# A change to a kernel

A Trainium2 kernel in Tile. Each change is traced through the code before it is run; then its result is given, and at the end why.

## The inputs

From the reference program:

~~~python
D_MODEL = 1024
BATCH = 1
SEQ = 1024
DEPTH = 1
HEAD_DIM = 64
SSM_WIDTH = 3 * D_MODEL // 8
FFT_WIDTH = D_MODEL // 4
ATT_WIDTH = D_MODEL - SSM_WIDTH - FFT_WIDTH
SSM_GROUP = 16
SSM_GROUPS = SSM_WIDTH // SSM_GROUP
SSM_STATE = 64
FFT_HEADS = FFT_WIDTH // HEAD_DIM
N_Q_HEADS = ATT_WIDTH // HEAD_DIM
N_KV_HEADS = 2
GQA_GROUP = N_Q_HEADS // N_KV_HEADS
KV_WIDTH = N_KV_HEADS * HEAD_DIM
IN_WIDTH = SSM_WIDTH + FFT_WIDTH + ATT_WIDTH + 2 * KV_WIDTH
WINDOW = 128
BLOCK = 128
KV_SPAN = 3 * BLOCK
D_FF = ((8 * D_MODEL // 3 + 255) // 256) * 256
DT_MIN = 1e-3
DT_MAX = 1e-1
RMS_EPS = 1e-6
NEG_INF = -1e30
N_ATT_HEADS = 8
ATT_HEAD_DIM = 64
ATT_WIDTH_2 = N_ATT_HEADS * ATT_HEAD_DIM
KV_LATENT = 128
IDX_HEADS = 4
IDX_DIM = 64
TOPK_MAX = 256
Q_BLOCK = 128
N_MLP_GROUPS = 8
MLP_GROUP_DIM = 64
MLP_WIDTH = N_MLP_GROUPS * MLP_GROUP_DIM
CHUNK = 128
MIX_WIDTH = ATT_WIDTH_2 + MLP_WIDTH
D_FF_2 = 2816
DEEPNORM_ALPHA = float((2 * DEPTH) ** 0.25)
LN_EPS = 1e-5
def setup_inputs(seed=0):
    out = dict(first_inputs(seed))
    for name, value in second_inputs(seed + 1).items():
        if name != "x":
            out[name + "_2"] = value
    return out
def setup_inputs(seed=0):
    import zlib
    import numpy as np
    out = dict(_drawn_inputs(seed))
    spreads = {}
    factors = {'lam_re': 6.665, 'kv_norm_g_2': 2.704}
    for name, (base, spread) in spreads.items():
        noise = np.random.default_rng([zlib.crc32(name.encode()), seed]).standard_normal(out[name].shape)
        drawn = base * np.exp(spread * noise) if base else spread * noise
        out[name] = __import__('jax').numpy.asarray(drawn.astype(out[name].dtype))
    for name, factor in factors.items():
        out[name] = (out[name] * factor).astype(out[name].dtype)
    return out
~~~

## The kernel

This version passes the check below. Parts that the changes do not touch are left out, as marked.

~~~python
from contextlib import ExitStack, contextmanager
import numpy as np
import concourse.bass as bass
import concourse.tile as tile
from concourse import mybir
F32 = mybir.dt.float32
F32R = mybir.dt.float32r
I32 = mybir.dt.int32
AF = mybir.ActivationFunctionType
OP = mybir.AluOpType
AX = mybir.AxisListType.X
S = 1024
D = 1024
KT = 8
NF = 22
FF = 2816
ALPHA = float(2.0 ** 0.25)
LN_EPS = 1e-5
RMS_EPS = 1e-6
LAG = 2
TOPK_ORDER = [7, 3, 2, 6, 5, 4]
class Kern:
    def __init__(self, tc, A, C, out, ctx):
        self.tc, self.nc, self.A, self.C, self.out = tc, tc.nc, A, C, out
        self.later = []
        self.cst = ctx.enter_context(tc.tile_pool(name="cst", bufs=1))
        self.xt = ctx.enter_context(tc.tile_pool(name="xt", bufs=1))
        self.accp = ctx.enter_context(tc.tile_pool(name="accp", bufs=1))
        self.dram = ctx.enter_context(tc.tile_pool(name="dram", bufs=1, space=bass.MemoryType.DRAM))
        self.psA = ctx.enter_context(tc.tile_pool(name="psA", bufs=2, space=bass.MemoryType.PSUM))
        self.psB = ctx.enter_context(tc.tile_pool(name="psB", bufs=4, space=bass.MemoryType.PSUM))
        self.xh = self.xt.tile([128, KT, S], F32R, name="xh")
        self.xl = self.xt.tile([128, KT, S], F32R, name="xl")
        self.acc = self.accp.tile([128, 8, 1024], F32, name="acc")
        self.ident = self.cst.tile([128, 128], F32, name="ident")
        self.nc.sync.dma_start(out=self.ident, in_=C["ident"])
    @contextmanager
    def weights(self, raws, parts, raws_first=False):
        with self.tc.tile_pool(name="wp", bufs=1, reuse_waits="tile", side="right") as self.wp:
            self.n_raw, self.n_part = raws, parts
            if raws_first:
                self.raw([128, 2048])
            self.part(0, [128, 1024])
            self.part(1, [128, 1024])
            yield
    def bankA(self, shape, dt=F32):
        return self.psA.tile(shape, dt, name="bA", tag="bA")
    def bankB(self, shape, dt=F32):
        return self.psB.tile(shape, dt, name="bB", tag="bB")
    def copy(self, out, in_, scale=None):
        if scale is None:
            self.nc.scalar.activation(out=out, in_=in_, func=AF.Copy)
        else:
            self.nc.scalar.activation(out=out, in_=in_, func=AF.Copy, scale=scale)
    def tt(self, out, a, b, op):
        self.nc.vector.tensor_tensor(out=out, in0=a, in1=b, op=op)
    def ts(self, out, a, s1, op0, s2=None, op1=None):
        if op1 is None:
            self.nc.vector.tensor_scalar(out=out, in0=a, scalar1=s1, scalar2=None, op0=op0)
        else:
            self.nc.vector.tensor_scalar(out=out, in0=a, scalar1=s1, scalar2=s2, op0=op0, op1=op1)
    def stt(self, out, a, s, b, op0, op1):
        self.nc.vector.scalar_tensor_tensor(out=out, in0=a, scalar=s, in1=b, op0=op0, op1=op1)
    def split(self, hi, lo, src):
        self.copy(hi, src)
        self.tt(lo, src, hi.bitcast(F32), OP.subtract)
    def mm3(self, out, wh, wl, xh, xl, start, stop):
        mm = self.nc.tensor.matmul
        mm(out, lhsT=wh, rhs=xh, start=start, stop=False)
        mm(out, lhsT=wh, rhs=xl, start=False, stop=False)
        mm(out, lhsT=wl, rhs=xh, start=False, stop=stop)
    def acc_tile(self, t, n=None):
        a = self.acc[:, t, :]
        return a if n is None else a.rearrange("p (n d) -> p n d", n=n)
    def raw(self, shape):
        return self.wp.tile(list(shape), F32, name="wr", tag="wr", bufs=self.n_raw)
    def load_cols(self, w, c0, n=256, eng=None):
        r = self.raw([128, KT, n])
        (eng or self.nc.sync).dma_start(out=r, in_=w[:, c0:c0 + n].rearrange("(k p) c -> p k c", p=128))
        return r
    def load_rows(self, w, r0, n=2):
        r = self.raw([128, n, 1024])
        self.nc.sync.dma_start(out=r, in_=w[r0:r0 + n * 128, :].rearrange("(k p) c -> p k c", p=128))
        return r
    def wsplit(self, src, shape):
        h, l = self.parts(shape)
        with self.tc.high_priority():
            self.split(h, l, src)
        return h, l
    def part(self, i, shape, dt=F32):
        return self.wp.tile(list(shape), dt, name="wpart", tag=("wh", "wl")[i], bufs=self.n_part)
    def parts(self, shape):
        return self.part(0, shape, F32R), self.part(1, shape, F32R)
    def rsqrt(self, pool, v, n, tag, y=None):
        if y is None:
            y = pool.tile([128, n], F32, name="rs_y", tag=tag + "y", bufs=2)
        t = pool.tile([128, n], F32, name="rs_t", tag=tag + "t", bufs=2)
        self.ts(t.bitcast(I32), v.bitcast(I32), 1, OP.logical_shift_right)
        self.ts(y.bitcast(I32), t.bitcast(I32), -1.0, OP.mult, float(0x5f3759df), OP.add)
        z = pool.tile([128, n], F32, name="rs_z", tag=tag + "z", bufs=2)
# ... lines 101 to 110 left out
    def down(self, gs, ws, first, after, tiles=range(8)):
        nc, acc = self.nc, self.acc
        for t in tiles:
            tk = slice(t * 128, (t + 1) * 128)
            for half in range(2):
                cols = slice(half * 512, half * 512 + 512)
                ps = self.bankB([128, 512])
                for j in range(2):
                    (gh, gl), (h, l) = gs[j], ws[j]
                    nc.tensor.matmul(ps, lhsT=gh[:, tk], rhs=h[:, cols], start=j == 0, stop=False)
                    nc.tensor.matmul(ps, lhsT=gh[:, tk], rhs=l[:, cols], start=False, stop=False)
                    nc.tensor.matmul(ps, lhsT=gl[:, tk], rhs=h[:, cols], start=False, stop=j == 1)
                if first:
                    self.copy(acc[:, t, cols], ps)
# ... lines 125 to 129 left out
    def flush(self, t):
        while self.later and self.later[0][0] <= t:
            self.later.pop(0)[1]()
    def ffn(self, up, loads, w2, first, after, cut, early=None):
        def w2s(rd):
            return [self.wsplit(rd[:, j, :], [128, 1024]) for j in range(2)]
# ... lines 136 to 167 left out
    def gparts(self, pool):
        return (pool.tile([128, S], F32R, name="gh", tag="gh", bufs=3),
                pool.tile([128, S], F32R, name="gl", tag="gl", bufs=3))
    def hf(self, pool):
        return pool.tile([128, 2, 256], F32, name="hf", tag="hf", bufs=2)
    def t4(self, pool, bufs):
        return pool.tile([128, 1024], F32, name="t4", tag="t4", bufs=bufs)
    def swiglu(self, w1, w3, w2, ln, last, spill=None, early=None):
        tc, nc = self.tc, self.nc
        xh, xl = self.xh, self.xl
        with tc.tile_pool(name="ff", bufs=1, reuse_waits="tile") as pool:
            def up(f, r1, r3):
# ... lines 180 to 182 left out
                def step(half):
                    if not us:
                        us.extend(self.wsplit(r[:, :, j * 128:(j + 1) * 128], [128, KT, 128]) for r in (r1, r3))
                    cols = slice(half * 512, half * 512 + 512)
                    ps = self.bankA([128, 2, 512])
                    for i, (h, l) in enumerate(us):
# ... lines 189 to 202 left out
    def ln_rows(self, ln, scale=1.0):
        rows = self.raw([128, 2, 1024])
        for i in range(2):
            self.nc.gpsimd.dma_start(out=rows[:, i, :], in_=self.A[ln[i]].to_broadcast([128, 1024]))
        if scale != 1.0:
            self.copy(rows, rows, scale=scale)
        return rows[:, 0, :], rows[:, 1, :]
    def ln_apply(self, out, t, g, b, stats):
        z = self.acc[:, t, :]
        self.stt(out, z, stats[0][:, t, 0:1], g, OP.subtract, OP.mult)
        self.stt(out, out, stats[1][:, t:t + 1], b, OP.mult, OP.add)
    def ln_tail(self, pool, ln, eps, last, bufs=5):
        nc, acc = self.nc, self.acc
        gb = []
        mv = self.cst.tile([128, 8, 2], F32, name="mv", tag="mv", bufs=2)
        rstd = self.cst.tile([128, 8], F32, name="rstd", tag="rstd", bufs=2)
        self.stats = (mv, rstd)
        def after(t):
            st = pool.tile([128, 2, 6], F32, name="bst", tag="bst", bufs=2)
# ... lines 222 to 228 left out
            v = pool.tile([128, 2], F32, name="lnv", tag="lnv", bufs=2)
# ... lines 230 to 245 left out
    def vectors(self, parts, eng, pool):
        m = sum(k for _, k in parts)
        name = parts[0][0]
        cols = self.cst.tile([128, m], F32, name="cols_" + name)
        rows = pool.tile([m, 128], F32, name="rows_" + name)
# ... lines 251 to 258 left out
    def small_vectors(self):
        self.ones = self.cst.tile([128, 128], F32, name="ones")
        self.nc.vector.memset(self.ones, 1.0)
        self.col_at = {}
        self.vectors([("c", 8), ("g_pre_mix", 8), ("b_ada", 48)], self.nc.sync, self.cst)
    def col(self, name, k, n=1):
        return self.col_at[name][:, k:k + n]
    def mod_load(self, j, k, r, n=2, eng=None):
        (eng or self.nc.gpsimd).dma_start(out=r, in_=self.A["w_ada"][0, k * 128:(k + n) * 128, j * 1024:(j + 1) * 1024]
                               .rearrange("(k p) c -> p k c", p=128))
    def mod_add(self, a, r, k):
        for i in range(2):
            cc = self.col("c", k + i)
            if k + i == 0:
                self.ts(a, r[:, i, :], cc, OP.mult)
            else:
                self.stt(a, r[:, i, :], cc, a, OP.mult, OP.add)
    def mod_sum(self, j, out, a):
        ps = self.bankB([128, 8])
        for m in range(8):
            self.nc.tensor.matmul(ps[:, m:m + 1], lhsT=a[:, m * 128:(m + 1) * 128], rhs=self.ones[:, 0:1],
                                  start=True, stop=True)
        self.tt(out, ps, self.col("b_ada", 8 * j, 8), OP.add)
    def mod_steps(self, j, a, tile, eng=None):
        for k in range(0, KT, 2):
            r = tile()
            self.mod_load(j, k, r, 2, eng or self.nc.sync)
            self.mod_add(a, r, k)
            yield
    def mod_first(self, sh, sc, pool):
# ... lines 289 to 297 left out
        for k in range(0, KT, 2):
            r1.append(pool.tile([128, 2, 1024], F32, name="wa", tag="wa", bufs=2))
            self.mod_load(1, k, r1[-1])
        yield
        a = pool.tile([128, 1024], F32, name="moda")
        cb = pool.tile([128, 8, 128], F32, name="modc")
# ... lines 304 to 322 left out
    def mod_row(self, g, gain, pool, name):
        self.tt(g, g, self.col(gain, 0, 8), OP.mult)
        ps = self.bankB([8, 128])
        self.nc.tensor.transpose(ps, g, self.ident)
        r = pool.tile([8, 128], F32, name="mrow", tag="mrow", bufs=2)
        self.copy(r, ps)
        d = self.dram.tile([1, 1024], F32, name=name)
        self.nc.gpsimd.dma_start(out=d.rearrange("o (r p) -> (o r) p", p=128), in_=r)
        return d
    def to_xt(self, xs, pair, xh, xl, pool, scale=None, bias=None, n=KT, at=0):
        nc = self.nc
        tk = slice(pair * 256, pair * 256 + 256)
# ... lines 335 to 349 left out
    def sumsq(self, out, x, junk):
        self.nc.scalar.activation(out=junk, in_=x, func=AF.Square, accum_out=out)
    def ssm_params(self, pool, tp):
        nc, A, tc = self.nc, self.A, self.tc
        tt, ts, stt = self.tt, self.ts, self.stt
        N = 24
        self.Bb = pool.tile([128, 2, N, 16], F32, name="Bb")
        self.PC = pool.tile([128, 2, N, 9], F32, name="PC")
        self.PB = pool.tile([128, 2, N, 8], F32, name="PB")
        self.Ta = pool.tile([128, 2, N, 16], F32, name="Ta")
        self.Tb = pool.tile([128, 2, N, 8], F32, name="Tb")
        self.rho = pool.tile([128, N], F32, name="rho")
        self.Ct = pool.tile([128, 3, 12, 16], F32, name="Ct")
        self.dsk = pool.tile([32, 12, 16], F32, name="dsk")
        n_t = [0]
        def tmp(dt=F32, shape=(128, N)):
            n_t[0] += 1
            return tp.tile(list(shape), dt, name=f"sp{n_t[0]}")
# ... lines 368 to 390 left out
        if True:
# ... lines 392 to 401 left out
            MAGIC = 12582912.0
# ... lines 403 to 459 left out
            PW = tmp(shape=(128, 2, N, 9))
# ... lines 461 to 465 left out
            def cmul(o, a, b, u, v):
                tt(u, a, b[0], OP.mult)
                tt(v, a[:, ::-1], b[1], OP.mult)
                tt(o[:, 0], u[:, 0], v[:, 0], OP.subtract)
                tt(o[:, 1], u[:, 1], v[:, 1], OP.add)
            def grow(T, at, m, b):
                cmul(T[:, :, :, at + m:at + 2 * m], T[:, :, :, at:at + m],
                     tuple(z[:, None, :, None].to_broadcast([128, 2, N, m]) for z in b), ub[:, :, :, :m],
                     vb[:, :, :, :m])
# ... lines 475 to 531 left out
    def ssm_input(self, b, ps, up):
        up = up.rearrange("p (s c) -> p s c", s=8)
        self.copy(up, ps.rearrange("p (c s) -> p s c", s=8)[:, ::-1, :])
        Ud = self.dram.tile([8, 16, 8, 128], F32, name=f"Ud{b}")
        self.nc.gpsimd.dma_start(out=Ud.rearrange("g c s k -> (g c) s k"), in_=up)
        return Ud
    def ssm(self, b, Ud, pool, yT):
        nc, tt = self.nc, self.tt
        q0, n0 = 4 * b, 8 * b
        n8 = slice(n0, n0 + 8)
        def T(shape, tag):
            return pool.tile(shape, F32, name=tag, tag=tag)
# ... lines 544 to 570 left out
        WC = T([128, 2, 2, 4, 9, 16], "WC")
        BD = Tz.rearrange("p a b -> p (a b)")[:, 0:512].rearrange("p (r n c) -> p r n c", r=2, n=8)
# ... lines 573 to 576 left out
        for d in range(2):
# ... lines 578 to 583 left out
            tt(w2, Ci, Pi, OP.mult)
            tt(WC[:, d, 0], WC[:, d, 0], w2, OP.subtract)
            tt(WC[:, d, 1], Cn, Pi, OP.mult)
            tt(w2, Ci, Pr, OP.mult)
            tt(WC[:, d, 1], WC[:, d, 1], w2, OP.subtract)
        G = T([32, 4, 15, 16], "Gy")
        for qq in range(0, 4, 2):
            ps = self.bankB([32, 2, 2, 8, 16])
            for i in range(2):
                q = qq + i
                for d in (1, 0):
                    sl = slice(1, 9) if d == 1 else slice(0, 8)
                    for ri in range(2):
                        nc.tensor.matmul(ps[:, i, d].rearrange("p s c -> p (s c)"), lhsT=BD[:, ri, 4 * d + q, :],
# ... lines 598 to 605 left out
        Gd = self.dram.tile([4, 2, 16, 240], F32, name=f"Gd{b}")
# ... lines 607 to 610 left out
        RI = T([128, 2, 8, 128], "RI")
        R, I = RI[:, 0], RI[:, 1]
        for d in range(2):
            s = slice(4 * d, 4 * d + 4)
            ps = [self.bankB([128, 4, 128]) for _ in range(2)]
            for ri in range(2):
# ... lines 617 to 621 left out
            co, si = cosT[:, s, :], sinT[:, s, :]
            sub, add = (OP.add, OP.subtract) if d == 0 else (OP.subtract, OP.add)
            tt(R[:, s, :], ps[0], co, OP.mult)
            tt(w, ps[1], si, OP.mult)
# ... lines 626 to 637 left out
        SS = T([128, 2, 8, 129], "WS")
        Sr, Si = SS[:, 0], SS[:, 1]
        for d in range(2):
            s = slice(4 * d, 4 * d + 4)
            w = T([128, 4, 128], "tmp")
            co, si = cosT[:, s, :], sinT[:, s, :]
            o = slice(1, 129) if d == 0 else slice(0, 128)
            z = 0 if d == 0 else 128
            sub, add = (OP.subtract, OP.add) if d == 0 else (OP.add, OP.subtract)
            nc.gpsimd.memset(SS[:, :, s, z:z + 1], 0.0)
            tt(Sr[:, s, o], R[:, s, :], co, OP.mult)
# ... lines 649 to 654 left out
        for gp in range(2):
            ps = self.bankB([128, 4, 8, 16])
            h = gp * 64
            for q in range(4):
                out = ps[:, q].rearrange("p t c -> p (t c)")
                nc.tensor.matmul(out, lhsT=U[:, 2 * q + gp, :], rhs=Tz[:, 2 * q + gp, :], start=True, stop=False)
                for d in range(2):
                    o = slice(0, 128) if d == 0 else slice(1, 129)
                    e = slice(1, 9) if d == 0 else slice(0, 8)
                    for ri, X in ((0, Sr), (1, Si)):
                        nc.tensor.matmul(out, lhsT=X[h:h + 64, 4 * d + q, o],
                                         rhs=WC[h:h + 64, d, ri, q, e, :].rearrange("p t c -> p (t c)"),
                                         start=False, stop=d == 1 and ri == 1)
            nc.scalar.activation(out=y[:, :, gp::2, :].rearrange("p t g c -> p g t c"), in_=ps,
                                 func=AF.Gelu_apprx_tanh)
        yv = yT.rearrange("p (c t) -> p c t", t=8)
        for t0 in (0, 4):
# ... lines 672 to 674 left out
            self.copy(yv[:, :, t0:t0 + 4], ps.rearrange("p t c -> p c t"))
    def ssm_glu(self, yT, ch, cl, wg, m):
        nc = self.nc
        ps = self.bankA([128, 2, 512])
        for h in range(2):
            for k in range(3):
                nc.tensor.matmul(ps[:, h, :], lhsT=wg[:, k, m * 128:(m + 1) * 128], rhs=yT[k][:, h * 512:(h + 1) * 512],
                                 start=k == 0, stop=k == 2)
        sg = self.part(0, [128, 1024])
        nc.scalar.activation(out=sg, in_=self.flat(ps), func=AF.Sigmoid)
        self.tt(sg, sg, yT[m], OP.mult)
        self.split(ch[:, m, :], cl[:, m, :], sg)
    def fft_weights(self, pool, tp):
        nc, C = self.nc, self.C
        self.cw = cw = pool.tile([128, 2, 2, 128], F32, name="cw")
        self.alt = pool.tile([128, 2], F32, name="alt")
        nc.gpsimd.dma_start(out=self.alt, in_=C["alt"])
        self.mid = pool.tile([128, 2, 2], F32, name="mid")
        nc.gpsimd.memset(cw, 0.0)
        wf = tp.tile([128, 2, 64], F32, name="wf")
        nc.gpsimd.dma_start(out=wf, in_=self.A["w_fft"][0].rearrange("(a h) d e -> (h d) a e", h=2))
        ph = tp.tile([128, 2, 128], F32, name="ph")
# ... lines 697 to 701 left out
        for h in range(2):
            r = slice(h * 64, h * 64 + 64)
            self.copy(cw[r, :, :, r], ps[r])
    def fft(self, fT, ch, cl):
        nc, C, tt = self.nc, self.C, self.tt
        cw = self.cw
# ... lines 708 to 713 left out
        for p in range(2):
            tt(fe[:, p, 1:512], fT[p][:, 1:512], fT[p][:, 1023:512:-1], OP.add)
            tt(fo[:, p, 1:512], fT[p][:, 1:512], fT[p][:, 1023:512:-1], OP.subtract)
            self.copy(fe[:, p, 0:1], fT[p][:, 0:1])
        nc.gpsimd.memset(fo[:, :, 0:1], 0.0)
# ... lines 719 to 736 left out
        for p in range(2):
            c = slice(p * 128, (p + 1) * 128)
            yb, ym = self.bankA([128, 2, 512]), self.bankB([128, 2])
            for j in range(4):
# ... lines 741 to 744 left out
            for i in range(2):
                nc.scalar.activation(out=y[:, i:512:2], in_=yb[:, 0, i::2], func=AF.Identity, bias=mid[:, p, i:i + 1])
            tt(y[:, 1023:512:-1], y[:, 1:512], yb[:, 1, 1:512], OP.add)
            tt(y[:, 0:512], y[:, 0:512], yb[:, 1, :], OP.subtract)
            nc.scalar.activation(out=y[:, 512:513], in_=ym[:, 0:1], func=AF.Identity, bias=mid[:, p, 0:1])
            self.split(ch[:, 3 + p, :], cl[:, 3 + p, :], y)
        yield
    def window(self, qT, kz, v, ch, cl, pool, tile, between, fill):
        nc, A, C = self.nc, self.A, self.C
        ba = pool.tile([128, 6, 384], F32, name="ba")
        nc.sync.dma_start(out=ba, in_=C["wbias"])
        sink = pool.tile([128, 6], F32, name="sink")
        nc.sync.dma_start(out=sink, in_=A["sink"].to_broadcast([128, 6]))
        kbs = [[m for m in (n - 1, n, n + 1) if 0 <= m < 8] for n in range(8)]
        Ps, sts = {}, {}
        def scores(n, hs):
            kb = kbs[n]
            W = 128 * len(kb)
            off = (kb[0] - n + 1) * 128
            if n not in Ps:
                Ps[n] = tile()
                sts[n] = pool.tile([128, 5, 6], F32, name="st", tag="st", bufs=3)
            for h in hs:
                kv, j = divmod(h, 3)
                ps = self.bankB([128, 384])
                nc.tensor.matmul(ps[:, :W], lhsT=qT[j][:, n * 128:(n + 1) * 128],
                                 rhs=kz[kv][:, kb[0] * 128:kb[0] * 128 + W], start=True, stop=True)
                nc.vector.tensor_tensor_reduce(out=Ps[n][:, h, :W], in0=ps[:, :W], in1=ba[:, h, off:off + W], scale=1.0,
                                               scalar=sink[:, h:h + 1], op0=OP.add, op1=OP.max,
                                               accum_out=sts[n][:, 0, h:h + 1])
        def exps(n):
            P, st, W = Ps[n], sts[n], 128 * len(kbs[n])
            self.ts(st[:, 1, :], st[:, 0, :], -1.0, OP.mult)
            self.tt(st[:, 2, :], sink, st[:, 0, :], OP.subtract)
            for h in range(6):
                p = P[:, h, :W]
                nc.scalar.activation(out=p, in_=p, func=AF.Exp, bias=st[:, 1, h:h + 1], accum_out=st[:, 3, h:h + 1])
            nc.scalar.activation(out=st[:, 2, :], in_=st[:, 2, :], func=AF.Exp)
        def norm(n):
            P, st, W = Ps[n], sts[n], 128 * len(kbs[n])
            self.tt(st[:, 3, :], st[:, 3, :], st[:, 2, :], OP.add)
            nc.vector.reciprocal(out=st[:, 4, :], in_=st[:, 3, :])
            for h in range(6):
                p = P[:, h, :W]
                self.ts(p, p, st[:, 4, h:h + 1], OP.mult)
        between[0]()
        between[1]()
        scores(0, range(6))
        exps(0)
        between[2]()
        norm(0)
        scores(1, range(6))
        exps(1)
        next(fill, None)
        norm(1)
        for n in range(8):
            P, kb, N = Ps[n], kbs[n], n + 2
            po = self.bankB([128, 3, 128])
            PTs = {}
            def turn(i):
                if i >= len(kb):
                    return
                pt = self.bankA([128, 6, 128])
                for h in range(6):
                    nc.tensor.transpose(pt[:, h, :], P[:, h, i * 128:(i + 1) * 128], self.ident)
                PTs[i] = pool.tile([128, 6, 128], F32, name="PT", tag="PT", bufs=3)
                self.copy(PTs[i], pt)
            def out(i):
                if i >= len(kb):
                    return
                for kv in range(2):
                    r = slice(kv * 64, kv * 64 + 64)
                    nc.tensor.matmul(po[r].rearrange("p j q -> p (j q)"), lhsT=v[:, kb[i], r],
                                     rhs=PTs[i][:, 3 * kv:3 * kv + 3, :].rearrange("p j q -> p (j q)"),
                                     start=i == 0, stop=i == len(kb) - 1)
            def ahead(a):
                if N < 8:
                    scores(N, (a, a + 1))
            turn(0)
            ahead(0)
            turn(1)
            out(0)
            ahead(2)
            turn(2)
            out(1)
            ahead(4)
            out(2)
            if N < 8:
                exps(N)
            tk = slice(n * 128, (n + 1) * 128)
            self.split(ch[:, 5:8, tk], cl[:, 5:8, tk], po)
            next(fill, None)
            if N < 8:
                norm(N)
    def proj(self, unit, xh, xl):
        h, l = unit
        ps = self.bankA([128, 2, 512])
        for half in range(2):
            c = slice(half * 512, half * 512 + 512)
            for k in range(KT):
                self.mm3(ps[:, half, :], h[:, k, :], l[:, k, :], xh[:, k, c], xl[:, k, c], k == 0, k == KT - 1)
        return ps
    def flat(self, ps):
        return ps.rearrange("p a n -> p (a n)")
    def first(self, gs, sh, pool):
# ... lines 850 to 855 left out
        mods = self.mod_first(sh, gs, pool)
        next(mods)
        def compute():
            next(mods)
            for p in range(2):
                self.first_norm([self.acc_tile(4 * p + t) for t in range(4)], pool,
                                [self.bankA([128, 1024]) for _ in range(4)])
            next(mods)
            self.stt(gs, gs, 1.0, self.col("g_pre_mix", 0, 8), OP.add, OP.mult)
            for h in range(2):
                for k in range(0, KT, 2):
                    for p in (2 * h, 2 * h + 1):
                        self.to_xt([self.acc_tile(2 * p + t)[:, k * 128:] for t in range(2)], p, xh, xl, pool,
                                   gs[:, k:], sh[:, k:], 2, k)
        return compute
    def mixer1(self):
# ... lines 872 to 874 left out
        f8 = lambda name: cst.tile([128, 8], F32, name=name)
        gs, sh, self.gs_f, self.sh_f = f8("gs_m"), f8("sh_m"), f8("gs_f"), f8("sh_f")
        with tc.tile_pool(name="py", bufs=1, reuse_waits="tile") as py:
            yT = [py.tile([128, 1024], F32, name=f"yT{b}") for b in range(3)]
            with self.weights(2, 2):
                with tc.tile_pool(name="fp", bufs=1, reuse_waits="tile") as fp:
                    with tc.tile_pool(name="p1", bufs=1, reuse_waits="tile") as pp:
                        with tc.tile_pool(name="sp", bufs=1, reuse_waits="tile") as sp:
                            with tc.tile_pool(name="n1", bufs=1, reuse_waits="tile") as pool:
                                params = self.ssm_params(pp, sp)
                                next(params)
                                self.small_vectors()
                                compute = self.first(gs, sh, pool)
                                wu = [self.load_cols(w, 0, 256, nc.gpsimd), self.load_cols(w, 256, 128, nc.gpsimd)]
                                next(params)
                                next(params)
                                compute()
                                next(params)
                                next(params)
                            self.fft_weights(fp, sp)
                            self.vectors([("g_post_mix", 8), ("g_pre_ffn", 8), ("g_post_ffn", 8), ("ln1_g_2", 8),
                                          ("ln1_b_2", 8), ("ln2_g_2", 8), ("ln2_b_2", 8)], nc.gpsimd, sp)
                        def unit(r, j):
                            return self.flat(self.proj(self.wsplit(r[:, :, j * 128:(j + 1) * 128], [128, KT, 128]), xh, xl))
# ... lines 899 to 901 left out
                        with tc.tile_pool(name="ssm", bufs=1, reuse_waits="tile") as pool:
                            for b in range(3):
                                self.ssm(b, Ud[b], pool, yT[b])
                            ch, cl = xh, xl
                            kz = [self.acc_tile(3), self.acc_tile(4)]
                            fT = [self.acc_tile(5), self.acc_tile(6)]
# ... lines 908 to 914 left out
                            for i in range(2):
                                a, z = slice(i * 64, i * 64 + 64), slice(64 - i * 64, 128 - i * 64)
                                self.copy(kz[i][a], ps[a])
                                nc.gpsimd.memset(kz[i][z], 0.0)
# ... lines 919 to 925 left out
                            for j in (1, 2, 0):
                                h, l = self.parts([128, KT, 128])
                                with tc.high_priority():
                                    for i, rr in enumerate((ra, rb)):
                                        c = slice(i * 64, i * 64 + 64)
                                        self.split(h[:, :, c], l[:, :, c], rr[:, :, j * 64:j * 64 + 64])
                                self.copy(qT[j], self.flat(self.proj((h, l), xh, xl)), scale=0.125)
                            fft = self.fft(fT, ch, cl)
                    with tc.tile_pool(name="att", bufs=1, reuse_waits="tile") as pool:
                        ma = [pool.tile([128, 1024], F32, name=f"ma{j}") for j in range(3)]
                        pts = [pool.tile([128, 6, 128], F32, name="PT", tag="PT", bufs=3) for _ in range(3)]
                        def probs():
                            return pool.tile([128, 6, 384], F32, name="P", tag="P", bufs=3)
                        def fill():
                            for j in (1, 2):
                                yield from self.mod_steps(2 + j, ma[j], lambda: self.raw([128, 2, 1024]))
                        E = mybir.EngineType
                        with tc.manual_schedule(engines={E.DVE, E.PE, E.Activation}):
                            next(fft)
                            for _ in self.mod_steps(2, ma[0], lambda: probs().rearrange("p h k -> p (h k)")[:, :2048]
                                                    .rearrange("p (a c) -> p a c", a=2), nc.gpsimd):
                                pass
                            next(fft)
                            wg = pool.tile([128, 3, 384], F32, name="wg")
                            nc.sync.dma_start(out=wg, in_=A["w_glu"][0].rearrange("(k p) c -> p k c", p=128))
                            self.window(qT, kz, v, ch, cl, pool, probs,
                                        [lambda m=m: self.ssm_glu(yT, ch, cl, wg, m) for m in range(3)], fill())
                        gt = pool.tile([128, 8], F32, name="gt")
                        for j, o in enumerate((gt, self.sh_f, self.gs_f)):
# ... lines 955 to 957 left out
    def first_norm(self, xs, pool, junk=None):
        ss = pool.tile([128, len(xs)], F32, name="ss", tag="ss", bufs=2)
        for i, x in enumerate(xs):
            self.sumsq(ss[:, i:i + 1], x, junk[i] if junk else self.t4(pool, 2))
        self.ts(ss, ss, 1.0 / D, OP.mult, RMS_EPS, OP.add)
        r = self.rsqrt(pool, ss, len(xs), "fn")
        for i, x in enumerate(xs):
            self.ts(x, x, r[:, i:i + 1], OP.mult)
    def residual(self, y, gt, x, out, pool, tag, bufs=5, scratch=None):
        ss = pool.tile([128, 1], F32, name="rss", tag=tag + "s", bufs=2)
        if scratch is None:
            scratch = junk = self.t4(pool, bufs)
        else:
            junk = y
        self.sumsq(ss, y, scratch)
        self.ts(ss, ss, 1.0 / D, OP.mult, RMS_EPS, OP.add)
        r = self.rsqrt(pool, ss, 1, tag)
        self.stt(junk, y, r[:, 0:1], gt, OP.mult, OP.mult)
        self.tt(out, junk, x, OP.add)
    def mixer1_out(self):
        tc, nc, A = self.tc, self.nc, self.A
        ch, cl = self.xh, self.xl
        w = A["w_out"][0]
        self.x1d = self.dram.tile([S, D], F32, name="x1d")
        with tc.tile_pool(name="wo", bufs=1, reuse_waits="tile") as pool:
            W = {}
            order = (3, 4, 5, 6, 7, 0, 1, 2)
            for n in range(0, KT, 2):
                r = (pool.tile([128, 2, 1024], F32, name="ws", tag="ws", bufs=1) if n < 4 else self.raw([128, 2, 1024]))
# ... lines 987 to 993 left out
                for i, k in enumerate(order[n:n + 2]):
                    if n < 4:
                        W[k] = self.wsplit(r[:, i, :], [128, 1024])
                    else:
                        W[k] = (pool.tile([128, 1024], F32R, name=f"oh{k}"), pool.tile([128, 1024], F32R, name=f"ol{k}"))
                        self.split(*W[k], r[:, i, :])
            gt = self.raw([128, 1024])
            nc.gpsimd.dma_start(out=gt, in_=self.gt_row.to_broadcast([128, 1024]))
            xs = []
            for t in range(8):
                x = self.acc_tile(t)
                nc.gpsimd.dma_start(out=x, in_=A["x"][0, t * 128:(t + 1) * 128, :])
                tk = slice(t * 128, (t + 1) * 128)
                ps = self.bankA([128, 2, 512])
                for half in range(2):
                    c = slice(half * 512, half * 512 + 512)
                    for i, k in enumerate(order):
                        h, l = W[k]
                        nc.tensor.matmul(ps[:, half, :], lhsT=ch[:, k, tk], rhs=h[:, c], start=i == 0, stop=False)
                        nc.tensor.matmul(ps[:, half, :], lhsT=ch[:, k, tk], rhs=l[:, c], start=False, stop=False)
                        nc.tensor.matmul(ps[:, half, :], lhsT=cl[:, k, tk], rhs=h[:, c], start=False, stop=i == 7)
                self.residual(self.flat(ps), gt, x, x, pool, "r1", 2)
                nc.gpsimd.dma_start(out=self.x1d[tk, :], in_=x)
                xs.append(x)
                if t % 2:
                    self.first_norm(xs[t - 1:t + 1], pool)
                    self.later.append((t + LAG, lambda t=t: self.to_xt(xs[t - 1:t + 1], t // 2, ch, cl, pool, self.gs_f,
                                                                       self.sh_f)))
                self.flush(t)
            self.flush(99)
    def ffn1(self):
# ... lines 1025 to 1027 left out
        with tc.tile_pool(name="ffc", bufs=1, reuse_waits="tile") as pool:
            cw = pool.tile([128, 176], F32, name="cw")
            rows = pool.tile([88, 2, 128], F32, name="cwr")
# ... lines 1031 to 1038 left out
            def conv(u, ps, j, a, e):
                nc.scalar.activation(out=u[:, a:e], in_=ps[:, a:e], func=AF.Identity, scale=cw[:, 44 + j:45 + j],
                                     bias=cw[:, 132 + j:133 + j])
                b = max(a, 1)
                self.stt(u[:, b:e], ps[:, b - 1:e - 1], cw[:, j:j + 1], u[:, b:e], OP.mult, OP.add)
                self.stt(u[:, b - 1:e - 1], ps[:, b:e], cw[:, 88 + j:89 + j], u[:, b - 1:e - 1], OP.mult, OP.add)
# ... lines 1045 to 1048 left out
                def mm(i, half):
                    c = slice(half * 512, half * 512 + 512)
                    h, l = us[i]
                    for k in range(KT):
                        self.mm3(ps[i][:, half, :], h[:, k, :], l[:, k, :], xh[:, k, c], xl[:, k, c], k == 0,
                                 k == KT - 1)
                def glu(a, e):
                    g, v = uv
                    nc.scalar.activation(out=g[:, a:e], in_=g[:, a:e], func=AF.Gelu_apprx_tanh)
                    self.tt(g[:, a:e], g[:, a:e], v[:, a:e], OP.mult)
                    self.split(gh[:, a:e], gl[:, a:e], g[:, a:e])
                def begin():
                    us.extend(self.wsplit(r[:, :, j:j + 128], [128, KT, 128]) for r in (rg, rv))
# ... lines 1062 to 1075 left out
                def one():
                    begin()
                    for i, c in enumerate((f, NF + f)):
                        ps.append(self.bankA([128, 2, 512]))
                        mm(i, 0)
                        uv.append(self.t4(pool, 5))
                        conv(uv[i], self.flat(ps[i]), c, 0, 512)
                    glu(0, 384)
                def two():
                    for i, c in enumerate((f, NF + f)):
                        mm(i, 1)
                        conv(uv[i], self.flat(ps[i]), c, 512, 1024)
                    glu(384, 1024)
# ... lines 1089 to 1091 left out
            def early(f):
                if f == 0:
                    ma.append(pool.tile([128, 1024], F32, name="ma"))
                    for _ in self.mod_steps(5, ma[0], lambda: self.raw([128, 2, 1024])):
                        pass
                elif f == 8:
                    g = pool.tile([128, 8], F32, name="gt")
                    self.mod_sum(5, g, ma[0])
                    self.gt_row = self.mod_row(g, "g_post_ffn", pool, "gt_f")
            gt = []
            scr = pool.tile([128, 1024], mybir.dt.bfloat16, name="scr")
            def tail(t):
                if t == 0:
                    gt.append(self.raw([128, 1024]))
                    nc.gpsimd.dma_start(out=gt[0], in_=self.gt_row.to_broadcast([128, 1024]))
                x = self.t4(pool, 5)
                nc.gpsimd.dma_start(out=x, in_=self.x1d[t * 128:(t + 1) * 128, :])
                self.residual(acc[:, t, :], gt[0], x, x, pool, "r2", scratch=scr)
                self.copy(acc[:, t, :], x, scale=2.0 * ALPHA)
                pair.append(x)
                if t % 2:
                    xs = pair[-2:]
                    self.later.append((t + LAG, lambda: self.to_xt(xs, t // 2, xh, xl, pool)))
            self.ffn(up, lambda f: (self.load_cols(wu, f * 128), self.load_cols(wu, FF + f * 128)), A["w_down"][0],
                     True, tail, 3, early)
    def mixer2(self):
# ... lines 1118 to 1120 left out
        tt, ts, stt, copy = self.tt, self.ts, self.stt, self.copy
# ... lines 1122 to 1126 left out
        with tc.tile_pool(name="p2", bufs=1, reuse_waits="tile") as p2:
            cc = self.raw([128, 2048])
            cn, cT = cc[:, :1024].rearrange("p (t c) -> p t c", t=8), cc[:, 1024:]
            wi = p2.tile([128, 8, 4], F32, name="wi")
            with tc.tile_pool(name="p3", bufs=1, reuse_waits="tile") as p3:
                sc = p3.tile([128, n], F32, name="sc")
                caus = p3.tile([128, 3, 128], F32, name="caus")
                nc.gpsimd.dma_start(out=caus, in_=C["caus"])
                t4 = [p3.tile([128, 1024], F32, name=f"q{i}", tag=f"q{i}") for i in range(4)]
# ... lines 1136 to 1155 left out
                junk = p3.tile([128, 1024], mybir.dt.bfloat16, name="junk")
                c0 = p3.tile([128, 6], F32, name="c0")
                def count(b, out, v, op):
                    nc.vector.tensor_scalar(out=junk[:, :(b + 1) * 128], in0=sc[:, off[b]:off[b] + (b + 1) * 128],
                                            scalar1=v, scalar2=None, op0=op, op1=OP.add, accum_out=out)
                for b in range(2, 8):
                    W = (b + 1) * 128
                    s = sc[:, off[b]:off[b] + W]
                    for hd in range(4):
# ... lines 1165 to 1169 left out
                        rl = p3.tile([128, 1024], F32, name="rl", tag="rl", bufs=2)
# ... lines 1171 to 1184 left out
                kvg = p2.tile([128, 128], F32, name="kvg")
# ... lines 1186 to 1189 left out
                ss = p2.tile([128, 8], F32, name="css")
# ... lines 1191 to 1199 left out
                gb = p3.tile([128, 1024], F32, name="ggb", tag="rl", bufs=2)
# ... lines 1201 to 1243 left out
    def topk(self, sc, off, caus, c0, count, pool):
        nc = self.nc
        tt, ts, stt = self.tt, self.ts, self.stt
        B = TOPK_ORDER
# ... lines 1248 to 1250 left out
        nt = pool.tile([128, 18], F32, name="nt")
        nc.gpsimd.dma_start(out=nt, in_=self.C["nt511"])
        n = [0]
        def sm(m=6, dt=F32):
            n[0] += 1
            return pool.tile([128, m], dt, name=f"tk{n[0]}")
        junk2 = pool.tile([128, 1024], mybir.dt.bfloat16, name="junk2")
# ... lines 1258 to 1262 left out
        def flip(i, b):
            if i < 3:
                ts(sl[b], sl[b], sg[:, i:i + 1], OP.mult)
            else:
                self.copy(sl[b], sl[b], scale=sg[:, i:i + 1])
            tt(dg[b], dg[b], keep, OP.min)
# ... lines 1269 to 1287 left out
        for g in range(2):
# ... lines 1289 to 1308 left out
            for i, b in enumerate(gB):
                W = (b + 1) * 128
                e = pool.tile([128, 1024], F32, name="tke", tag="rl", bufs=2)
                cum = pool.tile([128, 1024], F32, name="tkc", tag="rl", bufs=2)
# ... lines 1313 to 1318 left out
    def gmlp(self, pool, wr, gb):
        nc, A, C, acc = self.nc, self.A, self.C, self.acc
        wsT = pool.tile([128, 8, 128], F32, name="wsT")
# ... lines 1322 to 1324 left out
        br = pool.tile([8, 128], F32, name="bsr")
        nc.gpsimd.dma_start(out=br, in_=A["gmlp_bs_2"][0])
        tri = pool.tile([128, 128], F32, name="tri")
# ... lines 1328 to 1332 left out
        bs = pool.tile([128, 8], F32, name="bs")
# ... lines 1334 to 1336 left out
        mv = pool.tile([128, 8, 2], F32, name="gmv")
        for t in range(8):
            st = pool.tile([128, 6], F32, name="gst", tag="gst", bufs=2)
            nc.vector.bn_stats(out=st, in_=acc[:, t, 512:])
            nc.vector.bn_aggr(out=mv[:, t, :], in_=st)
        v = pool.tile([128, 8], F32, name="gv")
# ... lines 1343 to 1359 left out
    def sparse(self, sc, off, caus, cn, cT, wuv, pool):
        nc, acc, xh, xl = self.nc, self.acc, self.xh, self.xl
        for b in [0, 1] + TOPK_ORDER:
            W = (b + 1) * 128
            tk = slice(b * 128, (b + 1) * 128)
            po = self.bankB([128, 4, 128])
            for hh in range(2):
                P = [self.part(hd % 2, [128, 1024]) for hd in range(4)]
                st = pool.tile([128, 4, 4], F32, name="sst", tag="sst", bufs=2)
# ... lines 1369 to 1391 left out
                for m in range(b + 1):
# ... lines 1393 to 1395 left out
                    if m % 2 == 0:
                        PT = pool.tile([128, 2, 512], F32, name="PT", tag="rl", bufs=2)
                    self.copy(PT[:, m % 2, :], pt.rearrange("p a b -> p (a b)"))
                    nc.tensor.matmul(pl, lhsT=cn[:, m, :], rhs=PT[:, m % 2, :], start=m == 0, stop=m == b)
                ol = pool.tile([128, 4, 128], F32, name="ol", tag="rl", bufs=2)
# ... lines 1401 to 1406 left out
    def mixer2_out(self):
# ... lines 1408 to 1410 left out
        with tc.tile_pool(name="wo2", bufs=1, reuse_waits="tile") as pool:
            W = []
            for k in range(0, KT, 2):
                r = self.load_rows(w, k * 128)
                for i in range(2):
                    if k + i < 4:
                        W.append(self.wsplit(r[:, i, :], [128, 1024]))
                    else:
                        h = pool.tile([128, 1024], F32R, name=f"oh{k + i}")
                        l = pool.tile([128, 1024], F32R, name=f"ol{k + i}")
# ... lines 1421 to 1442 left out
    def run(self):
        A = self.A
        self.mixer1()
        with self.weights(3, 4, True):
            self.rest()
    def rest(self):
        A = self.A
        self.mixer1_out()
        self.ffn1()
        self.x2d = self.dram.tile([S, D], F32, name="x2d")
# ... lines 1453 to 1456 left out
        def early(f):
            if f:
                return
            g, b = self.ln_rows(("ln2_g_2", "ln2_b_2"), 2.0 * ALPHA)
            for t in range(8):
                self.ln_apply(self.acc[:, t, :], t, g, b, stats)
        self.swiglu(A["ffn2_w1_2"][0], A["ffn2_w3_2"][0], A["ffn2_w2_2"][0], ("ln3_g_2", "ln3_b_2"), True,
                    early=early)
def constants():
# ... lines 1466 to 1474 left out
    alt = np.tile((-1.0) ** np.arange(128)[:, None], (1, 2))
# ... lines 1476 to 1484 left out
    return {
        "caus": caus,
        "nt511": np.concatenate([last + q - 510, np.tile(np.repeat([[-1, -2]], 3), (128, 1)),
                                 np.tile(last + 128 + [0, 0, 0, 1, 1, 1], (128, 1))], 1).astype(f),
        "tri": (kk[:, None] <= kk[None, :]).astype(f),
        "ident": np.eye(128, dtype=f),
        "m16": np.tile(np.eye(16, dtype=f), (2, 1)),
# ... lines 1492 to 1495 left out
_INS = [
# ... lines 1497 to 1502 left out
def kernel(**inputs):
# ... lines 1504 to 1508 left out
    A = {n: nc.dram_tensor("in_" + n, a.shape, F32, kind="ExternalInput").ap() for n, a in arrays.items()}
    C = {n: nc.dram_tensor("const_" + n, a.shape, F32, kind="ExternalInput").ap() for n, a in consts.items()}
    out = nc.dram_tensor("out", (1, S, D), F32, kind="ExternalOutput").ap()
# ... lines 1512 to 1519 left out
~~~

## The check

Each version is built for the chip and then run in the instruction-level simulator with its race detector on. The run must end, and the outputs must be finite and agree with the reference within bounds. A version can fail by a data race, a semaphore race, a deadlock, NaN or inf, wrong values, a read of memory that it has not written, or a refusal by the build. The simulator fills memory that was never written with NaN and refuses most reads of bytes that still belong to an earlier tile. Tile gives a tile its slot at its first write; tiles of one tag take their slots in the order in which the code first writes them, while other ready work may be reordered; a deadlock over slots is found when the kernel is built.

## Change 1, to the kernel above

~~~diff
--- before.py
+++ after.py
@@ -772,14 +772,19 @@
                 nc.vector.tensor_tensor_reduce(out=Ps[n][:, h, :W], in0=ps[:, :W], in1=ba[:, h, off:off + W], scale=1.0,
                                                scalar=sink[:, h:h + 1], op0=OP.add, op1=OP.max,
                                                accum_out=sts[n][:, 0, h:h + 1])
-        def exps(n):
-            P, st, W = Ps[n], sts[n], 128 * len(kbs[n])
+        def offsets(n):
+            st = sts[n]
             self.ts(st[:, 1, :], st[:, 0, :], -1.0, OP.mult)
             self.tt(st[:, 2, :], sink, st[:, 0, :], OP.subtract)
-            for h in range(6):
+        def exps(n, hs):
+            if n > 7:
+                return
+            P, st, W = Ps[n], sts[n], 128 * len(kbs[n])
+            for h in hs:
                 p = P[:, h, :W]
                 nc.scalar.activation(out=p, in_=p, func=AF.Exp, bias=st[:, 1, h:h + 1], accum_out=st[:, 3, h:h + 1])
-            nc.scalar.activation(out=st[:, 2, :], in_=st[:, 2, :], func=AF.Exp)
+            if 5 in hs:
+                nc.scalar.activation(out=st[:, 2, :], in_=st[:, 2, :], func=AF.Exp)
         def norm(n):
             P, st, W = Ps[n], sts[n], 128 * len(kbs[n])
             self.tt(st[:, 3, :], st[:, 3, :], st[:, 2, :], OP.add)
@@ -790,13 +795,13 @@
         between[0]()
         between[1]()
         scores(0, range(6))
-        exps(0)
+        offsets(0)
+        exps(0, range(6))
         between[2]()
         norm(0)
         scores(1, range(6))
-        exps(1)
-        next(fill, None)
-        norm(1)
+        offsets(1)
+        low = None
         for n in range(8):
             P, kb, N = Ps[n], kbs[n], n + 2
             po = self.bankB([128, 3, 128])
@@ -821,21 +826,28 @@
                 if N < 8:
                     scores(N, (a, a + 1))
             turn(0)
+            exps(n + 1, (0, 1))
+            turn(1)
             ahead(0)
-            turn(1)
+            if low:
+                low()
+            exps(n + 1, (2, 3))
             out(0)
+            turn(2)
             ahead(2)
-            turn(2)
+            exps(n + 1, (4, 5))
             out(1)
             ahead(4)
+            if N < 8:
+                offsets(N)
             out(2)
-            if N < 8:
-                exps(N)
-            tk = slice(n * 128, (n + 1) * 128)
-            self.split(ch[:, 5:8, tk], cl[:, 5:8, tk], po)
             next(fill, None)
-            if N < 8:
-                norm(N)
+            if n < 7:
+                norm(n + 1)
+            d = ch[:, 5:8, n * 128:(n + 1) * 128]
+            self.copy(d, po)
+            low = lambda: self.tt(cl[:, 5:8, n * 128:(n + 1) * 128], po, d.bitcast(F32), OP.subtract)
+        low()
     def proj(self, unit, xh, xl):
         h, l = unit
         ps = self.bankA([128, 2, 512])
~~~

### Trace

1. Hunks in order.
 - Hunk 1: `exps(n)` is divided. `offsets(n)` holds the two DVE operations on `st[:, 1, :]` and `st[:, 2, :]`. `exps(n, hs)` holds the ScalarE exponentials for some heads, returns for n > 7, and does the sink exponential only when 5 is in `hs`.
 - Hunk 2: the prologue calls `offsets(0)`, `exps(0, range(6))`, `norm(0)`, `scores(1, ...)` and `offsets(1)`. One `next(fill, None)`, `exps(1)` and `norm(1)` go. `low = None` is added.
 - Hunk 3: the loop body interleaves `exps(n + 1, ...)` with transposes (tag `bA`, tag `PT`), scores (tag `bB`) and `out`. `norm(n + 1)` replaces `norm(N)`. `self.split(ch, cl, po)` becomes a copy into `d` and a deferred lambda `low`, called in the next trip and once after the loop.

2. Does every exponential have its bias before it runs? `exps(0, range(6))` follows `offsets(0)`. In trip 0, `exps(1, (0, 1))` follows the prologue's `offsets(1)`. In trip 3, `exps(4, ...)` uses `sts[4]`: scores(4) ran in trip 2 as `ahead(0)`, `ahead(2)`, `ahead(4)`, and `offsets(4)` came after `ahead(4)` there. In trip 7, `exps(8, ...)` returns at `if n > 7`. Last offsets: trip 5, N = 7. Closed.

3. Does `norm(n + 1)` see all of `st[:, 3, :]` and `st[:, 2, :]`? Trip n issues heads (0, 1), (2, 3) and (4, 5), and the last call does the sink because 5 is in the tuple. `norm(n + 1)` stands after all three, guarded by `n < 7`. Block 0 is normalised in the prologue and blocks 1 to 7 in trips 0 to 6, so `turn` in trip n reads a normalised P. DVE reading ScalarE results is a cross-engine dependency, for which Tile emits the semaphores from the tile accesses. Closed.

4. Do the slots of `P` and `st` (3 each) hold? In trip 3 blocks 3 and 4 are live and scores(5) opens block 5, which takes block 2's slot. Block 2's last readers are the transposes of trip 2; the last use of `sts[2]` is `norm(2)` in trip 1. Three live at most. Closed.

5. `fill` is advanced once fewer. It yields from `mod_steps` for j = 1 and 2, each with k = 0, 2, 4, 6: 8 steps. The old code called `next` 1 + 8 times, the new one 8 times in the loop. Each step's `mod_add` stands before its `yield`, so the eighth `next` completes the eighth step. The sums are complete.

6. Do the transposes deadlock on `bA` or `PT`? `turn(1)` precedes `out(0)` and `turn(2)` precedes `out(1)`. `bA` has 2 buffers, each released by the copy into `PT`, issued at once in `turn`. At `turn(2)` tiles PT[0], PT[1] and PT[2] fill three slots. The next trip's `turn(0)` needs PT[0]'s slot, whose readers `out(0)` have been issued already. Nothing waits on a later instruction. Closed.

7. Bank order in `bB` (4 buffers). `po` is created at the top of a trip, but Tile gives its slot at the first write, in `out(0)`. Trip 2 intends: the old `po` pending, two score tiles from `ahead(0)`, then `low()` freeing the old `po`, then the new `po`. That is at most 4 and drains in order, provided that `low()` really reads the old `po`. This proviso needs the lambda's binding.

8. Which `po`, `n` and `d` does `low` read? The line is `low = lambda: self.tt(cl[:, 5:8, n * 128:(n + 1) * 128], po, d.bitcast(F32), OP.subtract)`. It has no default arguments. `n`, `po` and `d` are locals of `window`, and the `for` loop opens no new scope, so the lambda looks them up when it is called. By contrast, `lambda t=t:` in `mixer1_out` binds its value at creation.
 - Trip 0: `if low:` is false. At the end `d` is the view of `ch` columns 0:128, copied from po0, and `low` is created.
 - Trip 1: the top line `P, kb, N = Ps[n], kbs[n], n + 2` runs with n = 1, and `po = self.bankB([128, 3, 128])` rebinds `po` to a new tile, po1. After `ahead(0)`, `low()` runs: destination `cl[:, 5:8, 128:256]`, first input po1, second input `d`, still columns 0:128 of `ch`.
 - The first write to po1 is the matmul with `start=i == 0` in `out(0)`, which comes after `low()` and after `exps(n + 1, (2, 3))`. So the subtraction reads a tile that nothing has written.

9. Could the schedule put the matmul first? The block runs under `tc.manual_schedule(engines={E.DVE, E.PE, E.Activation})`, and dependencies follow the traced order: at the read no write of po1 exists, so no edge makes the DVE wait for `out(0)`. Rather, the matmul follows the read as a write-after-read. The read therefore takes bytes that belong to no written po1. Since a slot comes only with a first write, po1 has no slot at the read at all; the builder's precise response is not shown, but the access is a read before any write on every schedule.

10. Remaining trips. Trip 4: destination block 4, unwritten po4, `d` of block 3. Trip 7: destination block 7, unwritten po7, `d` of block 6. After the loop `low()` has n = 7, po7 and d7, all right, and overwrites block 7 correctly. Blocks 1 to 6 of `cl` keep bad residuals, and block 0 of `cl` at 5:8 is never given its residual. Even with the read let through, the low parts would be wrong. The old `split` wrote hi and lo in the same trip, so it had none of this.

11. Operand legality of the deferred operation: one PSUM input (`po`) and one SBUF input, on VectorE. The Trainium skill's PSUM page allows at most one tensor input from PSUM for a VectorE instruction, and this has one. Closed.

12. Weighing. The exponentials, norms, slots and fill count hold. The lambda's late binding is certain: in trip 1 `low()` reads the newly created `po` before `out(0)` has written it. That comes before the wrong residuals of step 10, which would be met only at the output comparison. A slot deadlock or a builder refusal is a lesser possibility, since the tile read has no slot. The forecast is a read of memory that was never written.

Verdict before the run: it reads memory that it has not written, or goes out of bounds (chance of passing: 3 in 100).

### Result

The version read memory that it had not written, or went out of bounds.

~~~text
RuntimeError: Attempt to read data for psum tensor bB_2314 (id: 117) accessed memory that's potentially conflicting with
  - bB_2296 (line 49, 
~~~

## Trying a fix

Step 8 found it: `low` binds late. The refused read is of `bB_2314`, id 117, likely po1, not yet written; its bytes may conflict with `bB_2296`, a tile from line 49, after which the message is cut. The lambda must keep its own trip's `n`, `po` and `d`.

~~~diff
--- before.py
+++ after.py
@@ -847,5 +847,5 @@
             d = ch[:, 5:8, n * 128:(n + 1) * 128]
             self.copy(d, po)
-            low = lambda: self.tt(cl[:, 5:8, n * 128:(n + 1) * 128], po, d.bitcast(F32), OP.subtract)
+            low = lambda n=n, po=po, d=d: self.tt(cl[:, 5:8, n * 128:(n + 1) * 128], po, d.bitcast(F32), OP.subtract)
         low()
     def proj(self, unit, xh, xl):
~~~

The defaults make each residual read a written `po` and its own hi copy, so all eight blocks of `cl` are right. The old `po` now lives past `ahead(0)`: with two score tiles that is three of four `bB` slots, and `low()` stands before the new `po` is first written. `exps`, `norm` and the eight fill steps remain ordered. A slot deadlock under the manual order is the main remaining risk, and looks small. Chance of passing: 90 in 100.

The patched version passed the check.

The run confirms that binding `n`, `po` and `d` at creation cures the fault and that the rest of the change passes with it; the patched version was not run on a chip. It does not measure how many `bB` slots are occupied at once. The patch adds no order and gives up nothing: `low()` still runs after `ahead(0)` of the next trip. The printed lambda in `tail` needs no mending, since each call has its own `xs` and `t`.

## Why change 1 failed

The deciding rule is Python's late binding, as the code's loop and lambda show it, plus the check's stated refusal of a read of bytes that still belong to an earlier tile. Before the change, `self.split(ch[:, 5:8, tk], cl[:, 5:8, tk], po)` used its operands at once, before the loop head could rebind them.

A chip would be harmed (not run): block 0 of `cl[:, 5:8]` never gets its residual, and blocks 1 to 6 get another tile's bytes minus the preceding block's high part.

The trace in hindsight. The forecast was right. Step 8 decided it, by listing what the captured names mean when `low()` is called in trip 1, and step 10's block count recounts correctly.

Step 9 rested partly on a guess about a tile read before its slot is given, and on the unprinted behaviour of `manual_schedule`. The result settles the first in part: the build finished, and the simulator stopped the read. The deadlock or build refusal left open in step 12 did not occur. The wrong residuals of step 10 come from the same lambda; the patched version does not have them.

To carry over. When a change defers an instruction into a lambda called in a later loop trip, check what each captured name is bound to at the call, above all a tile variable rebound at the loop head before that tile's first write.
